# A change to a kernel

A Trainium2 kernel in raw Bass. Each change is traced through the code before it is run; then its result is given, and at the end why.

## The inputs

From the reference program:

~~~python
D_MODEL = 1024
BATCH = 1
SEQ = 2048
DEPTH = 1
D_MIX = D_MODEL
D_LRU = D_MIX // 2
D_HY = D_MIX - D_LRU
LRU_HEADS = 8
LRU_HEAD_DIM = D_LRU // LRU_HEADS
LRU_CONV = 4
LRU_C = 8.0
HY_ORDER = 2
HY_CONV = 3
HY_BANDS = 16
HY_EMB = 2 * HY_BANDS + 1
HY_FFN = 64
HY_FAST_DECAY_PCT = 0.3
HY_SLOW_DECAY_PCT = 1.5
HY_DECAY_TARGET = 1e-2
D_IN = 2 * D_LRU + (HY_ORDER + 1) * D_HY
N_GROUPS = 4
EXPERTS_PER_GROUP = 8
N_EXPERTS = N_GROUPS * EXPERTS_PER_GROUP
TOP_K = 2
D_EXPERT = D_MODEL // 2
MOE_BLOCK = 128
EPS = 1e-6
kernel_name = "hybrid_lru_hyena_hmoe_encoder"
~~~

The reference program's inputs, by name, type and shape:

~~~text
x: float32 [1, 2048, 1024]
norm_mix_g: float32 [1, 1024]
w_in: float32 [1, 1024, 2560]
lru_conv_w: float32 [1, 4, 512]
lru_conv_b: float32 [1, 512]
lru_wr_f: float32 [1, 8, 64, 64]
lru_br_f: float32 [1, 512]
lru_wi_f: float32 [1, 8, 64, 64]
lru_bi_f: float32 [1, 512]
lru_lambda_f: float32 [1, 512]
lru_wr_b: float32 [1, 8, 64, 64]
lru_br_b: float32 [1, 512]
lru_wi_b: float32 [1, 8, 64, 64]
lru_bi_b: float32 [1, 512]
lru_lambda_b: float32 [1, 512]
hy_conv_w: float32 [1, 3, 1536]
hy_conv_b: float32 [1, 1536]
hy_filt_w1: float32 [1, 33, 64]
hy_filt_b1: float32 [1, 64]
hy_filt_freq1: float32 [1, 64]
hy_filt_w2: float32 [1, 64, 64]
hy_filt_b2: float32 [1, 64]
hy_filt_freq2: float32 [1, 64]
hy_filt_w3: float32 [1, 64, 2048]
hy_skip: float32 [1, 2, 512]
grp_norm_lru_g: float32 [1, 512]
grp_norm_hy_g: float32 [1, 512]
w_out: float32 [1, 1024, 1024]
norm_ffn_g: float32 [1, 1024]
router_group_w: float32 [1, 1024, 4]
router_group_b: float32 [1, 4]
router_expert_w: float32 [1, 1024, 32]
router_expert_b: float32 [1, 32]
exp_w1: float32 [1, 32, 1024, 512]
exp_w3: float32 [1, 32, 1024, 512]
exp_w2: float32 [1, 32, 512, 1024]
norm_final_g: float32 [1024]
~~~

## The kernel

This version passes the check below. Parts that the changes do not touch are left out, as marked.

~~~python
import math
from contextlib import ExitStack
import numpy as np
import concourse.bass as bass
from concourse import mybir
from concourse.bass import ds
P = 128
SEQ, D = 2048, 1024
CH = 512
KC = D // P
CT = CH // P
NCHUNK = SEQ // 512
EPS = 1e-6
N = 2 * SEQ
R = 64
# ... lines 16 to 23 left out
IDX_COLS = LEAD + N_BLOCKS + 2
# ... lines 25 to 29 left out
    def __init__(self, eng, sem, base=0):
        self.eng, self.sem, self.base, self.n = eng, sem, base, 0
# ... lines 32 to 35 left out
BASE = 16
# ... lines 37 to 53 left out
def load_and_norm(nc, dram, hT, ident):
# ... lines 55 to 59 left out
    with ExitStack() as ctx:
        sb = lambda name, shape, dt=F32: ctx.enter_context(nc.sbuf_tensor(name, shape, dt))
        sem = PhaseSemaphores(nc, ctx)
# ... lines 63 to 68 left out
        tp = [[ctx.enter_context(nc.psum_tensor(f"tp{s}{b}", [P, 512], F32)) for b in range(2)] for s in range(2)]
        feats, w1, w2 = sb("feats", [33, SEQ]), sb("w1", [33, P]), sb("w2", [P, P])
        vec = sb("vec", [P, 4])
        arg, rnd, z1, zz = sb("arg", [P, SEQ]), sb("rnd", [P, SEQ]), sb("zf1", [P, SEQ]), sb("zz1", [P, SEQ])
        flat = [ctx.enter_context(nc.psum_tensor(f"flat{n}", [P, 512], F32)) for n in range(4)]
        par_in, w2_zero, mlp_mm, arg_ready, mlp_sin, zz_out = (sem(n) for n in ("mlp_in", "w2_zero", "mlp_mm", "arg_ready", "mlp_sin", "zz_out"))
        N_PAR = 13
        x_in = [sem(f"x_in{g}") for g in range(GROUPS)]
        gain_in, ident_in = sem("gain_in"), sem("ident_in")
        squares, steps, rstd_ready = sem("squares"), sem("n_steps"), sem("rstd_ready")
# ... lines 79 to 83 left out
        def _(sp):
            load = lambda dst, src: sp.dma_start(dst, src).then_inc(par_in, 16)
# ... lines 86 to 98 left out
            sp.dma_start(dram["ZZ"], zz[:, :]).then_inc(zz_out, 16)
# ... lines 100 to 104 left out
        def _(act):
# ... lines 106 to 115 left out
            act.activation(zz[0:R, :], arg[0:R, :], ACT.Sin).then_inc(mlp_sin, 1)
            act.activation(zz[R:P, 1:SEQ][:, ::-1], arg[R:P, 1:SEQ], ACT.Sin).then_inc(mlp_sin, 1)
            act.wait_ge(ms_ready, BASE + 1)
            act.activation(rstd[:, :], rstd[:, :], ACT.Sqrt).then_inc(rstd_ready, 1)
            with act.Fori(0, NT // 2) as it:
                for s in range(2):
                    i = it * 2 + s
                    act.wait_ge(tp_ready, BASE + i + 1)
                    for b in range(2):
                        last = act.activation(hT[:, 4 * b:4 * b + 4, ds(i * P, P)],
                                              tp[s][b].rearrange("p (k t) -> p k t", k=4), ACT.Copy)
                    last.then_inc(evacuated, 1)
        @block.vector
        def _(dve):
            step = Steps(dve, steps)
            def reduce_range(b, f):
                for n in range(4):
                    last = dve.tensor_scalar(arg[:, n * 512:(n + 1) * 512], flat[n][:, :], vec[:, b:b + 1], vec[:, f:f + 1], ALU.add, ALU.mult)
                step(last)
                step(dve.tensor_scalar(rnd[:, :], arg[:, :], 1.0 / (2 * math.pi), MAGIC, ALU.mult, ALU.add))
                step(dve.tensor_scalar(rnd[:, :], rnd[:, :], MAGIC, None, ALU.subtract))
                for part in (C1, C2, C3):
                    step(dve.scalar_tensor_tensor(out=arg[:, :], in0=rnd[:, :], scalar=-part, in1=arg[:, :], op0=ALU.mult, op1=ALU.add))
                dve.tensor_scalar(arg[:, :], arg[:, :], 3.1415925, -3.1415925, ALU.min, ALU.max).then_inc(arg_ready, 1)
            dve.memset(zz[R:P, 0:1], 0.0)
            dve.wait_ge(par_in, BASE + 16 * N_PAR)
# ... lines 142 to 147 left out
            step(dve.tensor_scalar(ssq[:, :], ssq[:, :], 1.0 / D, EPS, ALU.mult, ALU.add))
# ... lines 149 to 152 left out
            with dve.Fori(0, NT // 2) as it:
                for s in range(2):
                    i = it * 2 + s
                    dve.wait_ge(evacuated, BASE + i + 1)
                    dve.scalar_tensor_tensor(out=xn[:, s, :], in0=X[:, ds(i, 1), :].rearrange("p a d -> p (a d)"),
                                             scalar=rstd[:, ds(i, 1)], in1=gain[:, :],
                                             op0=ALU.mult, op1=ALU.mult).then_inc(xn_ready, 1)
        @block.tensor
        def _(pe):
            pe.wait_ge(par_in, BASE + 16 * N_PAR)
            for n in range(4):
                last = pe.matmul(flat[n][:, :], w1[:, :], feats[:, n * 512:(n + 1) * 512], start=True, stop=True)
            last.then_inc(mlp_mm, 1)
            pe.wait_ge(mlp_sin, BASE + 1)
            for n in range(4):
                last = pe.matmul(flat[n][:, :], w2[:, :], z1[:, n * 512:(n + 1) * 512], start=True, stop=True)
            last.then_inc(mlp_mm, 1)
            pe.wait_ge(ident_in, BASE + 16)
            with pe.Fori(0, NT // 2) as it:
                for s in range(2):
# ... lines 173 to 175 left out
                    for k in range(KC):
                        last = pe.transpose(tp[s][k // 4][:, (k % 4) * P:(k % 4 + 1) * P],
                                            xn[:, s, k * P:(k + 1) * P], ident[:, :])
                    last.then_inc(tp_ready, 1)
Q_CONV_W, Q_CONV_B, Q_BR, Q_BI, Q_LAM = 0, 4, (5, 7), (6, 8), (9, 10)
Q_HW, Q_HB, Q_GA, N_Q = 11, 20, 23, 25
def project_and_lru(nc, dram, hT, ident):
    with ExitStack() as ctx:
        sb = lambda name, shape, dt=F32: ctx.enter_context(nc.sbuf_tensor(name, shape, dt))
        sem = PhaseSemaphores(nc, ctx)
        W = sb("W", [P, 4, KC, P])
        xraw = sb("xraw", [P, 2 + SEQ + 1])
        xc = sb("xc", [P, SEQ])
# ... lines 189 to 195 left out
        WG = sb("WG", [P, 4, P])
        prow = sb("prow", [P, P])
        zero = sb("zero", [P, 256])
        PT = sb("PT", [P, N_Q, CT])
        par = sb("par", [P, N_Q])
        sp8 = sb("sp8", [P, 6, 8])
        pj = [ctx.enter_context(nc.psum_tensor(f"pj{n}", [P, 512], F32)) for n in range(4)]
        tp = [ctx.enter_context(nc.psum_tensor(f"tr{n}", [P, 512], F32)) for n in range(4)]
        w_in = [sem(f"w_in{k}") for k in range(5)]
        par_in, zeroed, pt_t, pt_ready, lam_exp = sem("par_in"), sem("zeroed"), sem("pt_t"), sem("pt_ready"), sem("lam_exp")
        wg_in, mm_done, evac, par_ready = sem("wg_in"), sem("mm_done"), sem("evac"), sem("par_ready")
# ... lines 207 to 210 left out
        steps, if_free, lam_ready = sem("p_steps"), sem("p_act"), sem("lam_ready")
        w_v = dram["w_in"].rearrange("o (k p) n -> p (o k) n", p=P)
        USES = 9
# ... lines 214 to 216 left out
        L_out = [dram["L"][w] for w in range(3)]
        FILLED = SEQ * 2 + LEAD * P
        FILL = (N_SLOTS - FILLED) // CT
        block = sem.begin()
        @block.sync
        def _(sp):
            rows = [("lru_conv_w", Q_CONV_W), ("lru_conv_b", Q_CONV_B), ("lru_br_f", 5), ("lru_bi_f", 6),
                    ("lru_br_b", 7), ("lru_bi_b", 8), ("lru_lambda_f", 9), ("lru_lambda_b", 10),
                    ("hy_conv_w", Q_HW), ("hy_conv_b", Q_HB), ("grp_norm_lru_g", Q_GA), ("grp_norm_hy_g", Q_GA + 1)]
            sp.wait_ge(zeroed, BASE + 1)
            for name, q in rows:
                a = dram[name]
                v = a.rearrange("o j (r p) -> (o j r) p", p=P) if len(a.shape) == 3 else a.rearrange("o (r p) -> (o r) p", p=P)
                sp.dma_start(prow[q * CT:q * CT + v.shape[0], :], v).then_inc(par_in, 16)
            def load_w(k, c):
                _, col, slot, _ = tiles[k]
                sp.dma_start(W[:, slot, :, :], w_v[:, :, ds(c * P + col, P)]).then_inc(w_in[k], 16)
            def load_gates(c):
                for g, name in enumerate(gates):
                    for h in range(2):
                        src = dram[name].rearrange("o h i j -> (o h) i j")[ds(c * 2 + h, 1), :, :]
                        sp.dma_start(WG[R * h:R * h + R, g, R * h:R * h + R], src.rearrange("a i j -> (a i) j")).then_inc(wg_in, 16)
            def mm_of(c, use):
                sp.wait_ge(mm_done, BASE + c * (4 * USES) + 4 * (use + 1))
                sp.sem_inc(sp_passed, 1)
            def store_tiles(c, which):
                sp.wait_ge(tr_evac, BASE + c * 12 + 4 * (which + 1) + 4)
                sp.sem_inc(sp_passed, 1)
                sp.dma_start(L_out[which][:, :, ds(c * P, P)], tst[:, :, :]).then_inc(tst_out, 16)
# ... lines 246 to 248 left out
            def fill(c):
                rows = dram["YB"][ds(c * FILL + FILLED, FILL), :]
                sp.dma_start(rows.rearrange("(p b) (a n) -> p (b a) n", p=P, n=256),
                             zero[:, :].unsqueeze(1).broadcast_to([P, FILL // P * 4, 256])).then_inc(filled, 16)
            def iteration(c, more):
                mm_of(c, U_X)
                load_w(3, c)
                fill(c)
# ... lines 257 to 261 left out
                    mm_of(c, U_X1)
                    load_w(2, c + 1)
                store_tiles(c, 0)
                if more:
                    mm_of(c, U_X2)
                    load_w(0, c + 1)
                store_tiles(c, 1)
                if more:
                    mm_of(c, U_G)
                    load_w(4, c + 1)
                store_tiles(c, 2)
                sp.wait_ge(y_ready, BASE + c + 1)
                sp.dma_start(dram["YT"][:, :, ds(c, 1), :].rearrange("t p c n -> p t (c n)"),
                             T[1].rearrange("p (t n) -> p t n", n=P)).then_inc(y_out, 16)
            with sp.Fori(0, CT - 1) as c:
                iteration(c, True)
            iteration(CT - 1, False)
            sp.wait_ge(tst_out, BASE + 16 * 3 * CT)
            sp.wait_ge(y_out, BASE + 16 * CT)
            sp.wait_ge(filled, BASE + 16 * CT)
# ... lines 282 to 289 stand in the diff
            pe.transpose(tp[0][:, 0:P], prow[:, :], ident[:, :]).then_inc(pt_t, 1)
            pe.wait_ge(pt_ready, BASE + 1)
            def fill(c, use, lhs, rhs, n_k, need=None):
                for n in range(NCHUNK):
                    pe.wait_ge(evac, BASE + c * (4 * USES) + 4 * use + n + 1)
# ... lines 295 to 300 stand in the diff
                fill(c, use, lambda j: W[:, slot, j, :], lambda j, n: hT[:, j, n * 512:(n + 1) * 512], KC)
            def transposes(c, which, slot):
                pe.wait_ge(hc_ready, BASE + c * 3 + which + 1)
                v = hc[:, slot, :].rearrange("p (q l) -> p l q", l=NT)
                for b in range(4):
                    pe.wait_ge(tr_evac, BASE + c * 12 + 4 * which + b + 1)
                    for q in range(4):
                        last = pe.transpose(tp[b][:, q * P:(q + 1) * P], v[:, 4 * b + q], ident[:, :])
                    last.then_inc(tr_done, 1)
            with pe.Fori(0, CT) as c:
                project(c, 0)
                project(c, 1)
# ... lines 313 to 319 stand in the diff
                transposes(c, 1, 1)
                project(c, 4)
                transposes(c, 2, 0)
        @block.scalar
        def _(act):
            act.wait_ge(pt_ready, BASE + 1)
            act.activation(sp8[:, 0, :], sp8[:, 0, :], ACT.Exp, scale=-1.0).then_inc(lam_exp, 1)
            act.sem_inc(evac, 4)
            act.sem_inc(tr_evac, 4)
            act.wait_ge(lam_ready, BASE + 1)
            def evacuate(c, use, out, func=ACT.Copy, bias=None):
                for n in range(NCHUNK):
                    act.wait_ge(mm_done, BASE + c * (4 * USES) + 4 * use + n + 1)
                    if bias is None:
                        ins = act.activation(out(n), pj[n][:, :], func)
                    else:
                        ins = act.activation(out(n), pj[n][:, :], func, bias=bias)
                    ins.then_inc(evac, 1)
            def evacuate_transposes(c, which):
                act.wait_ge(tst_out, BASE + c * 48 + 16 * which)
                for b in range(4):
                    act.wait_ge(tr_done, BASE + c * 12 + 4 * which + b + 1)
                    act.activation(tst[:, 4 * b:4 * b + 4, :], tp[b].rearrange("p (t n) -> p t n", n=P), ACT.Copy).then_inc(tr_evac, 1)
            with act.Fori(0, CT) as c:
# ... lines 344 to 353 left out
                for d in range(2):
                    act.wait_ge(evac, BASE + c * (4 * USES) + 4 * (U_R[d] + 1) + 4)
# ... lines 356 to 369 left out
        def _(dve):
            step = Steps(dve, steps)
# ... lines 372 to 374 left out
            step(dve.tensor_copy(PT[:, :, :].rearrange("p q c -> p (q c)"), tp[0][:, 0:N_Q * CT]))
# ... lines 376 to 378 left out
            dve.tensor_tensor(sp8[:, 0, :], sp8[:, 1, :], sp8[:, 2, :], ALU.add).then_inc(pt_ready, 1)
            dve.wait_ge(lam_exp, BASE + 1)
            step(dve.tensor_scalar(sp8[:, 2, :], sp8[:, 0, :], 2.0, None, ALU.add))
# ... lines 382 to 385 left out
            for odd in range(15, 0, -2):
                step(dve.tensor_tensor(sp8[:, 4, :], sp8[:, 4, :], sp8[:, 3, :], ALU.mult))
                step(dve.tensor_scalar(sp8[:, 4, :], sp8[:, 4, :], 1.0 / odd, None, ALU.add))
            step(dve.tensor_tensor(sp8[:, 4, :], sp8[:, 4, :], sp8[:, 2, :], ALU.mult))
            step(dve.scalar_tensor_tensor(out=sp8[:, 4, :], in0=sp8[:, 4, :], scalar=2.0, in1=sp8[:, 1, :], op0=ALU.mult, op1=ALU.add))
# ... lines 391 to 393 left out
            def conv(step, out, raw, taps, q_w, stride, q_b, done):
                step(dve.tensor_scalar(out, raw[:, 0:SEQ], par[:, q_w:q_w + 1], par[:, q_b:q_b + 1], ALU.mult, ALU.add))
                for j in range(1, taps):
                    q = q_w + j * stride
                    ins = dve.scalar_tensor_tensor(out=out, in0=raw[:, j:j + SEQ], scalar=par[:, q:q + 1], in1=out,
                                                   op0=ALU.mult, op1=ALU.add)
# ... lines 400 to 402 left out
            with dve.Fori(0, CT) as c:
                step = Steps(dve, steps, c * PER_C + 27)
                dve.wait_ge(hc_ready, BASE + c * 3)
                dve.tensor_copy(par[:, :], PT[:, :, ds(c, 1)].rearrange("p q c -> p (q c)")).then_inc(par_ready, 1)
                dve.wait_ge(par_ready, BASE + c + 1)
                def hyena_conv(which, slot, use):
                    dve.wait_ge(evac, BASE + c * (4 * USES) + 4 * (use + 1) + 4)
                    dve.wait_ge(tr_done, BASE + c * 12 + (4 if which == 2 else 0))
                    conv(step, hc[:, slot, :], hraw[:, slot, :], 3, Q_HW + which, 3, Q_HB + which, hc_ready)
                def lru(d):
                    step(dve.reciprocal(Q[d][:, :], Q[d][:, :]))
                    step(dve.tensor_tensor(I[d][:, :], I[d][:, :], xc[:, :], ALU.mult))
# ... lines 415 to 417 left out
                    step(dve.tensor_scalar(Q[d][:, :], Q[d][:, :], 2.0, -1.0, ALU.mult, ALU.add))
                    o = slice(None, None, -1) if d else slice(None)
                    step(dve.tensor_tensor_scan(T[d][:, o], Q[d][:, o], I[d][:, o], 0.0, ALU.mult, ALU.add))
                dve.wait_ge(evac, BASE + c * (4 * USES) + 8)
                conv(step, xc[:, :], xraw, 4, Q_CONV_W, 1, Q_CONV_B, xc_ready)
                hyena_conv(0, 0, U_V)
                for d in range(2):
                    dve.wait_ge(tanh_ready, BASE + c * 2 + d + 1)
                    dve.tensor_scalar(Q[d][:, :], T[d][:, :], 1.0, None, ALU.add).then_inc(q1_ready, 1)
                dve.wait_ge(xc_ready, BASE + c + 1)
                dve.wait_ge(q1_ready, BASE + c * 2 + 2)
                lru(0)
                dve.sem_inc(if_free, 1)
                hyena_conv(1, 1, U_X1)
                lru(1)
                step(dve.tensor_tensor(T[0][:, :], T[0][:, :], T[1][:, :], ALU.add))
                hyena_conv(2, 0, U_X2)
                dve.wait_ge(evac, BASE + c * (4 * USES) + 4 * (U_G + 1) + 4)
                dve.tensor_tensor(T[1].rearrange("p (l q) -> p q l", q=P), T[0].rearrange("p (q l) -> p q l", l=NT),
                                  G.rearrange("p (q l) -> p q l", l=NT), ALU.mult).then_inc(y_ready, 1)
                n_steps = step.n
            assert n_steps == PER_C, n_steps
def filters(nc, dram, invn, cur):
    L = R // 2
    with ExitStack() as ctx:
        sb = lambda name, shape, dt=F32: ctx.enter_context(nc.sbuf_tensor(name, shape, dt))
        sem = PhaseSemaphores(nc, ctx)
        w3 = sb("w3", [P, 2, 512])
# ... lines 446 to 453 stand in the diff
        ka = sb("ka", [P, 2, 2, 512])
        kst = sb("kst", [P, 2, 2, 2, 512])
# ... lines 456 to 466 stand in the diff
            load = lambda dst, src: sp.dma_start(dst, src).then_inc(par_in, 16)
            load(zz[:, :], dram["ZZ"])
            for h in range(2):
                load(w3[R * h:R * h + R, :, :], dram["hy_filt_w3"].rearrange("o i (d r c) -> (o i) d r c", d=2, r=2)[:, h])
            load(fa[:, :], dram["fa_filter"])
            with sp.Fori(0, L // 4) as it:
                for s in range(4):
                    sp.wait_ge(k_ready, BASE + it * 8 + 2 * s - 6)
                    sp.dma_start(dec[:, s, :], dram["decay"][:, ds(it * 4 + s, 1), :].rearrange("p a c -> p (a c)")).then_inc(dec_in[s], 16)
                sp.dma_start(cur[:, ds(it * 2, 2), :], dram["L"][0][:, ds(it * 2, 2), :]).then_inc(cur_in, 16)
            sp.wait_ge(cur_in, BASE + 16 * (L // 4))
# ... lines 478 to 514 stand in the diff
                    pe.wait_ge(kst_ready, BASE + j * 2 + o - 3)
                    pe.matmul(pa[s % 2][o][:, :], fa[:, :], kt[:, s, o, :], start=True, stop=True).then_inc(fa_done, 1)
            generate(0, 0)
            with pe.Fori(0, L // 4 - 1) as it:
                for s in range(4):
                    generate(it * 4 + s + 1, s + 1)
                    transform(it * 4 + s, s)
            for s in range(4):
                if s < 3:
                    generate(L - 4 + s + 1, s + 1)
                transform(L - 4 + s, s)
            pe.wait_ge(summed, BASE + 1 + 8 * (L // 4))
            for o in range(2):
                last = pe.matmul(pk[0][o][:, :], ones[:, :], acc[:, o, :], start=True, stop=True)
# ... lines 529 to 564 stand in the diff
            dve.reciprocal(invn[:, :, :], acc[:, :, :]).then_inc(inv_ready, 1)
def conv_forward(nc, dram, o, cur, skip, stage):
    with ExitStack() as ctx:
        sb = lambda name, shape, dt=F32: ctx.enter_context(nc.sbuf_tensor(f"{name}_{o}", shape, dt))
        sem = PhaseSemaphores(nc, ctx, f"_a{o}")
        fa = sb("faz", [P, 2, P])
        pa = [[ctx.enter_context(nc.psum_tensor(f"za_{o}_{s}{h}", [P, 512], F32)) for h in range(2)] for s in range(4)]
        fa_in, skip_in, mm, evac, stored = sem("fa_in"), sem("skip_in"), sem("mm"), sem("evac"), sem("stored")
        block = sem.begin()
        @block.sync
        def _(sp):
            sp.dma_start(fa[:, :, :], dram["fa_signal"]).then_inc(fa_in, 16)
            sp.dma_start(skip[:, :], dram["hy_skip"].rearrange("a o c -> (a o) c")[o].partition_broadcast(P)).then_inc(skip_in, 16)
        @block.tensor
        def _(pe):
            pe.wait_ge(fa_in, BASE + 16)
            with pe.Fori(0, NT // 4) as it:
                for s in range(4):
                    for h in range(2):
                        pe.wait_ge(evac, BASE + it * 8 + 2 * s + h - 7)
                        pe.matmul(pa[s][h][:, :], fa[:, h, :], cur[:, ds(it * 4 + s, 1), :].rearrange("p a c -> p (a c)"),
                                  start=True, stop=True).then_inc(mm, 1)
        @block.scalar
        def _(act):
            with act.Fori(0, NT // 4) as it:
                for s in range(4):
                    for h in range(2):
                        act.wait_ge(mm, BASE + it * 8 + 2 * s + h + 1)
                        act.activation(stage[:, h, ds(it * 4 + s, 1), :].rearrange("p a c -> p (a c)"), pa[s][h][:, :], ACT.Copy).then_inc(evac, 1)
                act.wait_ge(evac, BASE + it * 8 + 8)
                four = lambda a: a[:, :, ds(it * 4, 4), :].rearrange("p h l c -> p h (l c)")
# ... lines 596 to 598 left out
        def _(pool):
            pool.wait_ge(skip_in, BASE + 16)
            with pool.Fori(0, NT) as t:
                pool.wait_ge(mm, BASE + t * 2 + 2)
                tile = cur[:, ds(t, 1), :].rearrange("p a c -> p (a c)")
                pool.tensor_tensor(tile, tile, skip[:, :], ALU.mult)
def conv_blocks(nc, dram, o, gate):
    with ExitStack() as ctx:
        sb = lambda name, shape, dt=F32: ctx.enter_context(nc.sbuf_tensor(f"{name}_{o}", shape, dt))
        sem = PhaseSemaphores(nc, ctx, f"_b{o}")
# ... lines 609 to 621 left out
        def _(sp):
            with sp.Fori(0, HALF // 4) as it:
                for s in range(4):
                    j = it * 4 + s
                    sp.wait_ge(inv, BASE + it * 4 + s - 3)
                    sp.dma_start(mats[:, s, :, :], dram["mats"][ds(j, 1)].rearrange("a p m n -> (a p) m n")).then_inc(landed[s], 16)
                    for dst, src in ((zin, SA), (kin, KA)):
                        sp.dma_start(dst[:, s, :], src[ds(j, 1)].rearrange("a n c -> (a n) c")).then_inc(landed[s], 16)
                sp.dma_start(gate[:, ds(it * 2, 2), :], dram["L"][1 + o][:, ds(it * 2, 2), :]).then_inc(gate_in, 16)
            sp.wait_ge(gate_in, BASE + 16 * (HALF // 4))
        @block.tensor
        def _(pe):
            with pe.Fori(0, HALF // 4) as it:
# ... lines 635 to 651 left out
        def _(act):
            with act.Fori(0, HALF // 4) as it:
                def signal(s):
                    act.wait_ge(fwd, BASE + it * 12 + 3 * s + 1)
                    act.wait_ge(uv_ready, BASE + it * 8 + 2 * s - 2)
                    act.activation(zs[:, s % 2, :], pz[s % 2][:, :], ACT.Copy).then_inc(zs_ready, 1)
                def result(s):
                    act.wait_ge(stored[s], BASE + it * 16)
                    act.wait_ge(inv, BASE + it * 4 + s + 1)
                    act.activation(qo[:, s, :], pq[s % 2][:, :], ACT.Copy).then_inc(q_evac, 1)
                    act.wait_ge(q_evac, BASE + it * 4 + s + 1)
                    act.dma_start(SI[ds(it * 4 + s, 1)].rearrange("a n c -> (a n) c"), qo[:, s, :]).then_inc(stored[s], 16)
# ... lines 664 to 671 left out
        def _(dve):
            with dve.Fori(0, HALF // 4) as it:
# ... lines 674 to 679 left out
def conv_inverse(nc, dram, o, cur, stage, gate, invn, rB, ident):
    with ExitStack() as ctx:
        sb = lambda name, shape, dt=F32: ctx.enter_context(nc.sbuf_tensor(f"{name}_{o}", shape, dt))
        sem = PhaseSemaphores(nc, ctx, f"_c{o}")
# ... lines 684 to 690 left out
        tp = [ctx.enter_context(nc.psum_tensor(f"pt_{o}_{s}", [P, 512], F32)) for s in range(2)]
# ... lines 692 to 694 left out
        tile = lambda t, a=cur: a[:, ds(t, 1), :].rearrange("p a c -> p (a c)")
# ... lines 696 to 703 left out
        def _(pe):
# ... lines 705 to 710 left out
            def transposes(t, s):
                pe.wait_ge(gated, BASE + t + 1)
                pe.wait_ge(zt_ready, BASE + t - 1)
                for q in range(4):
                    last = pe.transpose(tp[s % 2][:, q * P:(q + 1) * P], zn[:, s, q * P:(q + 1) * P], ident[:, :])
                last.then_inc(tr, 1)
# ... lines 717 to 723 left out
        def _(pool):
            with pool.Fori(0, NT // 4) as it:
                for s in range(4):
                    pool.wait_ge(scaled, BASE + it * 4 + s + 1)
                    pool.tensor_tensor(y[:, s, :], y[:, s, :], tile(it * 4 + s), ALU.add).then_inc(added, 1)
        @block.vector
        def _(dve):
# ... lines 731 to 750 left out
            if o == 1:
                dve.wait_ge(squared, BASE + NT)
                dve.tensor_scalar(ssq[:, :], ssq[:, :], 1.0 / CH, EPS, ALU.mult, ALU.add).then_inc(ms, 1)
                dve.wait_ge(ms, BASE + 1)
                dve.reciprocal(rB[:, :], ssq[:, :]).then_inc(ms, 1)
        if o == 1:
            @block.scalar
            def _(act):
                with act.Fori(0, NT // 4) as it:
                    for q in range(4):
# ... lines 761 to 763 left out
                        act.activation(junk[:, :], zn[:, q, :], ACT.Square, accum_out=ssq[:, ds(t, 1)]).then_inc(squared, 1)
                        act.wait_ge(tr, BASE + t + 1)
                        act.wait_ge(stored[s], BASE + (t - s) * 8)
                        act.activation(zt[:, s, :], tp[s][:, :], ACT.Copy).then_inc(zt_ready, 1)
                        act.wait_ge(zt_ready, BASE + t + 1)
                        act.dma_start(dram["YT"][ds(t, 1), :, 4:8, :].rearrange("a p c n -> (a p) (c n)"), zt[:, s, :]).then_inc(stored[s], 16)
# ... lines 770 to 829 left out
def output_projection(nc, dram, LG, gAB, rB, ident):
    NL = N_GROUPS + N_EXP
    with ExitStack() as ctx:
        sb = lambda name, shape, dt=F32: ctx.enter_context(nc.sbuf_tensor(name, shape, dt))
        sem = PhaseSemaphores(nc, ctx)
# ... lines 835 to 874 left out
        def _(sp):
# ... lines 876 to 892 left out
            with sp.Fori(1, NT // 4) as it:
                for s in range(4):
                    sp.wait_ge(x2_ready, BASE + it * 8 + 2 * s - 6)
                    sp.dma_start(yt[:, s, :, :], dram["YT"][ds(it * 4 + s, 1)].rearrange("a p k n -> (a p) k n")).then_inc(y_in[s], 16)
                    sp.wait_ge(x2_ready, BASE + it * 8 + 2 * s - 2)
                    sp.dma_start(xt[:, s % 2, :], x_t[ds(it * 4 + s, 1)].rearrange("a p d -> (a p) d")).then_inc(x_in[s % 2], 16)
        @block.gpsimd
        def _(pool):
            pool.memset(rw[:, :, :], 0.0).then_inc(rw_zero, 1)
            pool.memset(ones[:, :], 1.0).then_inc(rw_zero, 1)
            with pool.Fori(0, NT // 2) as it:
                for s in range(2):
                    t = it * 2 + s
                    pool.wait_ge(sq_ready, BASE + t + 1)
                    pool.tensor_tensor(sq[:, s, 0:256], sq[:, s, 0:256], sq[:, s, 256:512], ALU.add).then_inc(sum1, 1)
                    pool.wait_ge(sum1, BASE + t + 1)
                    pool.tensor_tensor(sq[:, s, 0:128], sq[:, s, 0:128], sq[:, s, 128:256], ALU.add).then_inc(sum2, 1)
        @block.tensor
        def _(pe):
            pe.wait_ge(rw_zero, BASE + 2)
            def half(t, q, banks, k0, done, free):
                pe.wait_ge(free, BASE + t * 2)
                pe.wait_ge(y_split, BASE + t + 1)
                for c in range(2):
                    for k in range(k0, k0 + 4):
                        for i, (y, w) in enumerate(((y_hi, wo_hi), (y_hi, wo_lo), (y_lo, wo_hi))):
                            last = pe.matmul(banks[c][:, :], y[:, q % 2, k, :], w[:, k, c * 512:(c + 1) * 512],
                                             start=(k == k0 and i == 0), stop=(k == k0 + 3 and i == 2))
                    last.then_inc(done, 1)
            def transposes(t, s):
                pe.wait_ge(h_ready, BASE + t + 1)
                pe.wait_ge(hT_ready, BASE + t * 2)
                for k in range(KC):
                    last = pe.transpose(pt[k // 4][:, (k % 4) * P:(k % 4 + 1) * P], h[:, s, k * P:(k + 1) * P], ident[:, :])
                    if k % 4 == 3:
                        last.then_inc(tr, 1)
            def logits(t):
                pe.wait_ge(hT_ready, BASE + t * 2 + 2)
                pe.wait_ge(lg_ready, BASE + t)
                for k in range(KC):
                    last = pe.matmul(pl[:, 0:P], hT[:, k, :], rw[:, k, :], start=(k == 0), stop=(k == KC - 1))
                last.then_inc(lg_mm, 1)
            def step(t, q, behind=2, ahead=True):
                s = q % 2
                pe.wait_ge(sum2, BASE + t + 1)
                pe.wait_ge(rA_ms, BASE + t)
                pe.matmul(psq[:, 0:P], sq[:, s, 0:P], ones[:, :], start=True, stop=True).then_inc(ssq_mm, 1)
                if not behind:
                    pe.wait_ge(w_ready, BASE + KC // 2)
                half(t, q, pA, 0, projA, xa_ready)
                if not behind:
                    pe.wait_ge(w_ready, BASE + KC)
                if behind > 1:
                    logits(t - 2)
                half(t, q, pB, 4, projB, x2_ready)
                if behind:
                    transposes(t - 1, 1 - s)
# ... lines 950 to 954 left out
        def _(act):
            def squares(t, q):
# ... lines 957 to 961 left out
                act.activation(y_hi[:, s, :, :], yt[:, q, :, :], ACT.Copy).then_inc(y_rounded, 1)
            def turned(t, s):
                for b in range(2):
                    act.wait_ge(tr, BASE + t * 2 + b + 1)
                    act.wait_ge(lg_mm, BASE + t)
                    act.activation(hT[:, 4 * b:4 * b + 4, :], pt[b].rearrange("p (k n) -> p k n", k=4), ACT.Copy).then_inc(hT_ready, 1)
                act.dma_start(dram["H2"][ds(t * P, P), :], h[:, s, :]).then_inc(h_out[s], 16)
            def step(t, q, behind=2, ahead=True):
                s = q % 2
                act.wait_ge(rA_ms, BASE + t + 1)
                act.activation(st[:, s, 2:3], st[:, s, 1:2], ACT.Sqrt).then_inc(rA_ready, 1)
                if ahead:
                    squares(t + 1, (q + 1) % 4)
                if behind:
                    turned(t - 1, 1 - s)
                act.wait_ge(x2_ready, BASE + t * 2 + 2)
                act.dma_start(dram["X2"][ds(t, 1)].rearrange("a p d -> (a p) d"), X2[:, q, :]).then_inc(x2_out[q], 16)
                act.wait_ge(s2_ready, BASE + t)
                act.activation(junk[:, :], X2[:, q, :], ACT.Square, accum_out=st[:, s, 4:5]).then_inc(s2_ready, 1)
                act.wait_ge(ms2, BASE + t + 1)
                act.activation(st[:, s, 6:7], st[:, s, 5:6], ACT.Sqrt).then_inc(rs2, 1)
# ... lines 983 to 990 left out
        def _(dve):
            def root(t, s, col, src, width, first, done):
                dve.tensor_scalar(st[:, s, col:col + 1], src, 1.0 / width, EPS, ALU.mult, ALU.add).then_inc(first, 1)
                dve.wait_ge(first, BASE + t + 1)
                dve.reciprocal(st[:, s, col + 1:col + 2], st[:, s, col:col + 1]).then_inc(done, 1)
            def add_bias(t):
                dve.wait_ge(lg_mm, BASE + t + 1)
                dve.tensor_tensor(LG[:, ds(t, 1), :].rearrange("p a n -> p (a n)"), pl[:, 0:NL], rb[:, :], ALU.add).then_inc(lg_ready, 1)
# ... lines 999 to 1003 left out
            def step(t, q, behind=2, ahead=True):
                s = q % 2
                dve.wait_ge(ssq_mm, BASE + t + 1)
                dve.wait_ge(rA_ready, BASE + t - 1)
                root(t, s, 0, psq[:, 0:1], CH, rA_first, rA_ms)
                dve.wait_ge(rA_ready, BASE + t + 1)
                dve.wait_ge(x_in[s], BASE + (t - s) * 8 + 16)
                for c in range(2):
                    dve.wait_ge(projA, BASE + t * 2 + c + 1)
                    dve.scalar_tensor_tensor(out=xt[:, s, c * 512:(c + 1) * 512], in0=pA[c][:, :], scalar=st[:, s, 2:3],
                                             in1=xt[:, s, c * 512:(c + 1) * 512], op0=ALU.mult, op1=ALU.add).then_inc(xa_ready, 1)
                if ahead:
                    split(t + 1, (q + 1) % 4)
                if behind > 1:
                    add_bias(t - 2)
                for c in range(2):
                    dve.wait_ge(projB, BASE + t * 2 + c + 1)
                    dve.wait_ge(xa_ready, BASE + t * 2 + 2)
                    dve.wait_ge(x2_out[q], BASE + (t - q) * 4)
                    dve.scalar_tensor_tensor(out=X2[:, q, c * 512:(c + 1) * 512], in0=pB[c][:, :], scalar=rB[:, ds(t, 1)],
                                             in1=xt[:, s, c * 512:(c + 1) * 512], op0=ALU.mult, op1=ALU.add).then_inc(x2_ready, 1)
                dve.wait_ge(s2_ready, BASE + t + 1)
                root(t, s, 4, st[:, s, 4:5], D, ms2_first, ms2)
                dve.wait_ge(rs2, BASE + t + 1)
                dve.wait_ge(h_out[s], BASE + (t - s) * 8)
                dve.wait_ge(tr, BASE + t * 2 - 2)
                dve.scalar_tensor_tensor(out=h[:, s, :], in0=X2[:, q, :], scalar=st[:, s, 6:7],
                                         in1=gain[:, :], op0=ALU.mult, op1=ALU.mult).then_inc(h_ready, 1)
# ... lines 1032 to 1044 left out
def route(nc, dram, LG, gates, slots, idx, nblk, ident):
    NL = N_GROUPS + N_EXP
    FAR = 99.0
    with ExitStack() as ctx:
        sb = lambda name, shape, dt=F32: ctx.enter_context(nc.sbuf_tensor(name, shape, dt))
        sem = PhaseSemaphores(nc, ctx)
# ... lines 1051 to 1054 left out
        zero = sb("zero6", [P, IDX_COLS], I32)
# ... lines 1056 to 1069 left out
        pp, pt = ctx.enter_context(nc.psum_tensor("pp", [P, 512], F32)), ctx.enter_context(nc.psum_tensor("ptot", [P, 512], F32))
        pr = ctx.enter_context(nc.psum_tensor("prows", [P, 512], F32))
        c_in, steps, e_ready, exp_done, M_ready, counted = (sem(n) for n in ("c_in", "r_steps", "e_ready", "exp_done", "M_ready", "counted"))
        filled, slots_ready, zeroed, rows_in, rows_ready, rows_t = (sem(n) for n in ("filled", "slots_ready", "zeroed6", "rows_in", "rows_ready", "rows_t"))
# ... lines 1074 to 1076 left out
        def _(sp):
            for dst, name in ((tri, "tri"), (ones, "ones"), (pos8, "pos8"), (thr, "thr"), (tok, "tok")):
                sp.dma_start(dst[:, :], dram[name]).then_inc(c_in, 16)
            sp.wait_ge(zeroed, BASE + 1)
            sp.dma_start(dram["slot_tok"].rearrange("(p b) o -> p (b o)", p=P), zero[:, :]).then_inc(filled, 16)
# ... lines 1082 to 1084 left out
        def _(pool):
            pool.memset(zero[:, :], 0).then_inc(zeroed, 1)
# ... lines 1087 to 1110 left out
        def _(dve):
# ... lines 1112 to 1134 left out
            dve.tensor_tensor(Ms[:, :, :], flat[0], flat[1], ALU.add).then_inc(M_ready, 1)
# ... lines 1136 to 1165 left out
def experts(nc, dram, nblk, idx, ident):
    with ExitStack() as ctx:
        sb = lambda name, shape, dt=F32: ctx.enter_context(nc.sbuf_tensor(name, shape, dt))
        sem = PhaseSemaphores(nc, ctx)
# ... lines 1170 to 1183 left out
        px, py = [bank("px0"), bank("px1")], [bank("pyy0"), bank("pyy1")]
# ... lines 1185 to 1217 left out
        def _(pool):
            def gather(B):
                pool.tensor_copy(cur[:, :], idx[:, ds(B + LEAD, 1)]).then_inc(idx_ready, 1)
# ... lines 1221 to 1236 left out
        def _(pe):
# ... lines 1238 to 1244 left out
            def transpose_x(B):
                pe.wait_ge(xg_in, B * 16 + 16)
                for h in range(2):
                    pe.wait_ge(xlo_ready, BASE + B * 2 + h - 1)
                    for k in range(4 * h, 4 * h + 4):
                        last = pe.transpose(px[h][:, (k % 4) * P:(k % 4 + 1) * P], xg[:, k * P:(k + 1) * P], ident[:, :])
                    last.then_inc(trx, 1)
            def transpose_a():
                for k in range(FT):
                    last = pe.transpose(pta[:, k * P:(k + 1) * P], a[:, k * P:(k + 1) * P], ident[:, :])
                last.then_inc(tra, 1)
# ... lines 1256 to 1359 left out
        sb = lambda name, shape, dt=F32: ctx.enter_context(nc.sbuf_tensor(name, shape, dt))
        sem = PhaseSemaphores(nc, ctx)
# ... lines 1362 to 1431 left out
            def step(t, q, ahead=True):
                if ahead:
                    add_expert(t + 1, (q + 1) % 4, 0)
                root(t, q)
                if ahead:
                    add_expert(t + 1, (q + 1) % 4, 1)
                scale(t, q)
# ... lines 1439 to 1457 left out
        sb = lambda stack, name, shape, dt=F32: stack.enter_context(nc.sbuf_tensor(name, shape, dt))
# ... lines 1459 to 1505 left out
~~~

## The check

Each version is built for the chip and then run in the instruction-level simulator with its race detector on. The run must end, and the outputs must be finite and agree with the reference within bounds. A version can fail by a data race, a semaphore race, a deadlock, NaN or inf, wrong values, a read of memory that it has not written, or a refusal by the build. The simulator fills memory that was never written with NaN and refuses most reads of bytes that still belong to an earlier tile.

## Change 1, to the kernel above

~~~diff
--- before.py
+++ after.py
@@ -282,8 +282,7 @@
         @block.gpsimd
         def _(pool):
             pool.memset(prow[:, :], 0.0)
-            pool.memset(zero[:, :], 0.0)
-            pool.memset(WG[:, :, :], 0.0).then_inc(zeroed, 1)
+            pool.memset(zero[:, :], 0.0).then_inc(zeroed, 1)
         @block.tensor
         def _(pe):
             pe.wait_ge(par_in, BASE + 16 * 12)
@@ -295,6 +294,15 @@
                     for k in range(n_k):
                         last = pe.matmul(pj[n][:, :], lhs(k), rhs(k, n), start=(k == 0), stop=(k == n_k - 1))
                     last.then_inc(mm_done, 1)
+            def gate_heads(c, g):
+                def head(h, n):
+                    rows = slice(R * h, R * h + R)
+                    return pe.matmul(pj[n][rows, :], WG[rows, g, rows], xc[rows, n * 512:(n + 1) * 512], start=True, stop=True)
+                for n in range(NCHUNK):
+                    pe.wait_ge(evac, BASE + c * (4 * USES) + 4 * (2 + g) + n + 1)
+                    head(n % 2, n)
+                for n in range(NCHUNK):
+                    head(1 - n % 2, n).then_inc(mm_done, 1)
             def project(c, k):
                 _, _, slot, use = tiles[k]
                 pe.wait_ge(w_in[k], BASE + c * 16 + 16)
@@ -313,7 +321,7 @@
                 pe.wait_ge(xc_ready, BASE + c + 1)
                 pe.wait_ge(wg_in, BASE + c * (16 * 8) + 16 * 8)
                 for g in range(4):
-                    fill(c, 2 + g, lambda j, g=g: WG[:, g, :], lambda j, n: xc[:, n * 512:(n + 1) * 512], 1)
+                    gate_heads(c, g)
                 project(c, 2)
                 transposes(c, 0, 0)
                 project(c, 3)
@@ -446,8 +454,6 @@
         fa = sb("fa", [P, P])
         ones = sb("ones", [P, P])
         zz = sb("zz", [P, SEQ])
-        zb = sb("zb", [P, 4, P])
-        mask = sb("mask", [P, 2, R])
         dec = sb("dec", [P, 4, 512])
         kt = sb("kt", [P, 4, 2, 512])
         acc = sb("acc", [P, 2, 512])
@@ -456,11 +462,12 @@
         pk = [[ctx.enter_context(nc.psum_tensor(f"pk{s}{o}", [P, 512], F32)) for o in range(2)] for s in range(2)]
         pa = [[ctx.enter_context(nc.psum_tensor(f"pa{s}{o}", [P, 512], F32)) for o in range(2)] for s in range(2)]
         par_in = sem("f_in")
-        steps, dec_in, zb_ready, kgen, k_ready = sem("f_steps"), [sem(f"dec_in{s}") for s in range(4)], sem("zb_ready"), sem("kgen"), sem("k_ready")
+        steps, dec_in, kgen, k_ready = sem("f_steps"), [sem(f"dec_in{s}") for s in range(4)], sem("kgen"), sem("k_ready")
         fa_done, kst_ready, kst_out, norm_mm, inv_ready = sem("fa_done"), sem("kst_ready"), [sem(f"kst_out{i}") for i in range(2)], sem("norm_mm"), sem("inv_ready")
-        summed, mask_ready, abs_ready = sem("summed"), sem("mask_ready"), sem("abs_ready")
+        summed, abs_ready = sem("summed"), sem("abs_ready")
         cur_in = sem("cur_in")
         N_PAR = 4
+        zview = zz.rearrange("p (q l) -> p l q", l=L)
         block = sem.begin()
         @block.sync
         def _(sp):
@@ -478,37 +485,25 @@
         @block.gpsimd
         def _(pool):
             pool.memset(ones[:, :], 1.0)
-            pool.wait_ge(par_in, BASE + 16 * N_PAR)
-            pool.wait_ge(mask_ready, BASE + 1)
             pool.memset(acc[:, :, :], 0.0).then_inc(summed, 1)
-            view = zz.rearrange("p (q l) -> p l q", l=L)
-            def spread(j, s):
-                pool.wait_ge(kgen, BASE + j * 2 - 6)
-                pool.tensor_tensor(zb[:, s % 4, :].rearrange("p (h q) -> p h q", h=2),
-                                   view[:, ds(j, 1), :].broadcast_to([P, 2, R]), mask[:, :, :], ALU.mult).then_inc(zb_ready, 1)
-            def add_up(j, s):
-                for o in range(2):
-                    pool.wait_ge(abs_ready, BASE + j * 2 + o + 1)
-                    pool.wait_ge(summed, BASE + j * 2 + 1)
-                    pool.tensor_tensor(acc[:, o, :], acc[:, o, :], ka[:, s % 2, o, :], ALU.add).then_inc(summed, 1)
-            spread(0, 0)
-            spread(1, 1)
-            with pool.Fori(0, L // 4 - 1) as it:
+            with pool.Fori(0, L // 4) as it:
                 for s in range(4):
-                    spread(it * 4 + s + 2, s + 2)
-                    add_up(it * 4 + s, s)
-            for s in range(4):
-                if s < 2:
-                    spread(L - 4 + s + 2, s + 2)
-                add_up(L - 4 + s, s)
+                    for o in range(2):
+                        pool.wait_ge(abs_ready, BASE + it * 8 + 2 * s + o + 1)
+                        pool.wait_ge(summed, BASE + it * 8 + 2 * s + o)
+                        pool.tensor_tensor(acc[:, o, :], acc[:, o, :], ka[:, s % 2, o, :], ALU.add).then_inc(summed, 1)
         @block.tensor
         def _(pe):
             pe.wait_ge(par_in, BASE + 16 * N_PAR)
             def generate(j, s):
-                pe.wait_ge(zb_ready, BASE + j + 1)
+                def direction(h, o):
+                    rows = slice(R * h, R * h + R)
+                    return pe.matmul(pk[s % 2][o][rows, :], zview[rows, ds(j, 1), :].rearrange("p a q -> p (a q)"), w3[rows, o, :], start=True, stop=True)
                 pe.wait_ge(k_ready, BASE + j * 2 - 2)
-                for o in range(2):
-                    pe.matmul(pk[s % 2][o][:, :], zb[:, s % 4, :], w3[:, o, :], start=True, stop=True).then_inc(kgen, 1)
+                direction(0, 0)
+                direction(1, 1)
+                direction(1, 0).then_inc(kgen, 1)
+                direction(0, 1).then_inc(kgen, 1)
             def transform(j, s):
                 for o in range(2):
                     pe.wait_ge(k_ready, BASE + j * 2 + o + 1)
@@ -529,36 +524,44 @@
             last.then_inc(norm_mm, 1)
         @block.scalar
         def _(act):
-            with act.Fori(0, L // 4) as it:
-                for pair in range(2):
+            def magnitude(j, s):
+                for o in range(2):
+                    act.wait_ge(k_ready, BASE + j * 2 + o + 1)
+                    act.wait_ge(summed, BASE + j * 2 + o - 2)
+                    act.activation(ka[:, s % 2, o, :], kt[:, s % 4, o, :], ACT.Abs).then_inc(abs_ready, 1)
+            def keep(it, s):
+                pair = s // 2
+                if s % 2 == 0:
                     act.wait_ge(kst_out[pair], BASE + it * (16 * 2))
-                    for s in (2 * pair, 2 * pair + 1):
-                        for o in range(2):
-                            act.wait_ge(fa_done, BASE + it * 8 + 2 * s + o + 1)
-                            act.activation(kst[:, pair, o, s % 2, :], pa[s % 2][o][:, :], ACT.Copy).then_inc(kst_ready, 1)
+                for o in range(2):
+                    act.wait_ge(fa_done, BASE + it * 8 + 2 * s + o + 1)
+                    act.activation(kst[:, pair, o, s % 2, :], pa[s % 2][o][:, :], ACT.Copy).then_inc(kst_ready, 1)
+                if s % 2 == 1:
                     act.wait_ge(kst_ready, BASE + it * 8 + 4 * pair + 4)
                     for o in range(2):
                         act.dma_start(dram["KA"][o][:, ds(it * 4 + 2 * pair, 2), :], kst[:, pair, o, :, :]).then_inc(kst_out[pair], 16)
+            magnitude(0, 0)
+            with act.Fori(0, L // 4 - 1) as it:
+                for s in range(4):
+                    magnitude(it * 4 + s + 1, s + 1)
+                    keep(it, s)
+            for s in range(4):
+                if s < 3:
+                    magnitude(L - 4 + s + 1, s + 1)
+                keep(L // 4 - 1, s)
             for pair in range(2):
                 act.wait_ge(kst_out[pair], BASE + 16 * 2 * (L // 4))
         @block.vector
         def _(dve):
             step = Steps(dve, steps)
-            step(dve.memset(mask[:, :, :], 0.0))
-            for h in range(2):
-                last = dve.memset(mask[R * h:R * h + R, h, :], 1.0)
-            last.then_inc(mask_ready, 1)
             with dve.Fori(0, L // 4) as it:
                 for s in range(4):
                     dve.wait_ge(dec_in[s], BASE + it * 16 + 16)
                     for o in range(2):
                         dve.wait_ge(kgen, BASE + it * 8 + 2 * s + o + 1)
                         dve.wait_ge(fa_done, BASE + it * 8 + 2 * s + o - 7)
+                        dve.wait_ge(abs_ready, BASE + it * 8 + 2 * s + o - 7)
                         dve.tensor_tensor(kt[:, s, o, :], pk[s % 2][o][:, :], dec[:, s, :], ALU.mult).then_inc(k_ready, 1)
-                        dve.wait_ge(k_ready, BASE + it * 8 + 2 * s + o + 1)
-                        dve.wait_ge(summed, BASE + it * 8 + 2 * s + o - 2)
-                        dve.scalar_tensor_tensor(out=ka[:, s % 2, o, :], in0=kt[:, s, o, :], scalar=-1.0, in1=kt[:, s, o, :],
-                                                 op0=ALU.mult, op1=ALU.max).then_inc(abs_ready, 1)
             dve.wait_ge(norm_mm, BASE + 1)
             for o in range(2):
                 step(dve.tensor_scalar(acc[:, o, :], pk[0][o][:, :], EPS, None, ALU.add))
~~~

### Trace

1. Hunks in order.
 - LRU Pool block: drops `memset(WG)`; `zeroed` moves to the `zero` memset.
 - LRU PE block: adds `gate_heads` (banks `pj[0..3]`, `WG`, `xc`, `evac`, `mm_done`).
 - LRU loop: four `fill` calls become `gate_heads(c, g)`.
 - Filter buffers and semaphores: drops `zb`, `mask`, `zb_ready`, `mask_ready`; adds `zview`.
 - Filter Pool: drops `spread`; the add loop waits on `abs_ready` and, with a new count, on `summed` (`acc`, `ka`).
 - Filter PE: `generate` makes four half matmuls into `pk`.
 - Filter ACT: adds `magnitude` (`kt` to `ka`) and splits out `keep`.
 - Filter DVE: drops the mask and the absolute value; adds an `abs_ready` wait.

2. Is a cleared part of `WG` still read? The loads write `WG[R * h:R * h + R, g, R * h:R * h + R]`, and `head` reads `WG[rows, g, rows]` with `rows = slice(R * h, R * h + R)`. Only written diagonal blocks are read, after `wg_in` reaches 128 more per `c`. `prow` is cleared before `zero` on the same queue, each core works through its own share in order, and the instruction signals only when all eight cores are done, so `zeroed` covers both.

3. Gate matmuls. K=64 and M=64; for h=1 the operands start at partition 64 and so does the output, so the tile positions are (0,0) and (64,64). Both are legal starts. Order for one gate: (h0,b0), (h1,b1), (h0,b2), (h1,b3), then (h1,b0), (h0,b1), (h1,b2), (h0,b3). Each half writes its own two quadrants, and the `start=True` zero region is bank × written quadrants, so neither half disturbs the other. The Trainium skill's TensorE page states that matmuls start and complete in program order, so the increment on the second half of bank n covers its first half. Neighbouring matmuls use different banks.

4. Can the four early `evac` waits block? For c=0, g=0 they are BASE+9..12. ACT adds 4 at the start, and uses 0 and 1 add 8 more, giving 12. They depend only on the preceding use, whose four `mm_done` increments are already issued. Mid loop, g=2 waits for 17..20: 4 + 16 = 20 after uses 0 to 3. The last gate, g=3, waits up to 24, supplied by use 4. Each gate still gives four `mm_done` in n order. No cycle.

5. Filter `generate`. `L=32`, so `zview` is [128, 32, 64], and `zview[rows, ds(j,1), :]` merges a size-1 dim with q at step 32: 64 columns on 64 partitions. The old product used `zb` with `mask` equal to 1 where partition half and column half match. Hence the output half h was the sum over partition half h only, which is what the new half matmuls compute. `zz`, both halves of `w3` and `fa` are the four loads behind `par_in`.

6. `kgen`: the order is (h0,o0), (h1,o1), (h1,o0)+1, (h0,o1)+1. The first count completes bank o0 and the second completes o1. DVE waits 2j+o+1, which matches. Reuse of `pk[s % 2]` waits `k_ready` ≥ 2j-2, the end of j-2. DVE reading o0 while PE writes o1 touches two banks.

7. `kt` reuse. DVE at j writes slot j%4, last read by `transform(j-4)` and `magnitude(j-4)`. The needed counts are 2(j-4)+o+1 = 2j+o-7 for both `fa_done` and `abs_ready`, and both waits stand there. At j=4, o=0 they ask for 1; at j=31, o=1 for 56. Correct.

8. `ka` reuse. `magnitude(j)` overwrites `ka[j%2, o]`, read by add number 2(j-2)+o. With the memset as count 1, that add makes `summed` 2j+o-2, the value waited on. At j=2, o=0 this is 2: memset plus add 0. Correct.

9. Deadlock of the filter phase. ACT runs magnitude 0, then magnitude j+1 and keep j; PE runs generate 0, then generate j+1 and transform j. Magnitude j+1 needs `k_ready` 2j+3+o, which comes from generate j+1 and DVE; DVE needs only work of j-3. Its `summed` need, 2j+o, reaches back to adds of j-1. Keep j needs transform j, which needs `kst_ready` 2j+o-3 from keep j-2. The epilogue covers j=29..31 and keep 28..31. No cycle. The `kst_out` waits, it*32 per pair, are unchanged in value.

10. Pool add loop. Number the adds m = 8·it+2·s+o. Lines: `pool.memset(acc[:, :, :], 0.0).then_inc(summed, 1)`, then `pool.wait_ge(summed, BASE + it * 8 + 2 * s + o)` and an add that reads and writes `acc[:, o, :]`. The memset brings `summed` to BASE+1, add m to BASE+m+2.
 - m=2: waits BASE+2, reached by add 0, which last wrote `acc[:,0]`. Good.
 - m=1: waits BASE+1, reached by the memset. Good.
 - m=63: waits BASE+63, reached by add 61. Good.
 - m=0: waits BASE+0. `summed` starts at BASE, since PE's final wait is BASE+1+64 for one memset and 64 adds. The wait is already met before the memset finishes.
 The old line waited `BASE + j * 2 + 1`, which is BASE+1 for j=0.

11. Is add 0 ordered behind the memset another way? It also waits `abs_ready` ≥ BASE+1, from `magnitude(0, 0)`. That waits `k_ready` ≥ BASE+1 and `summed` ≥ BASE-2. `k_ready` comes from DVE after `dec_in`, `kgen` and waits below BASE; `kgen` comes from PE after `par_in` and `k_ready` ≥ BASE-2. Nothing in that chain waits for the Pool memset.

12. Does the Pool queue itself order them? Both instructions cover all 128 partitions, so each Q7 core reads what that core wrote. The skill's GPSIMD page says that completion gates what waits on the semaphore and does not hold back the next Pool instruction; its measured stale case is a read of another core's partitions, so it does not settle this one. The kernel gives evidence: `pool.wait_ge(sum1, BASE + t + 1)` stands between two Pool adds on the same partitions, and ACT waits `s2_ready` before it rewrites its own `junk`. Same-engine dependencies are kept by semaphores here. On the chip the real gap is long, so values would probably be right; a check by ordering sees read and write of `acc[:, 0, :]` after the memset with no edge.

13. Finish of the phase: PE waits `summed` ≥ BASE+65 before it reads `acc` and `ones`; DVE rewrites `acc` after `norm_mm`. The skill's ScalarE page lists `abs` as a filler function in every table set, and `ACT.Abs` here has SBUF operands. These hold.

14. Weighing: the half matmuls, the `kt`/`ka` counts and the pipeline order hold. One fault remains, the first add into `acc[:, 0, :]`, whose wait is one short of the memset. It lacks an edge on every schedule, so the forecast is a data race on `acc`; the doubt is whether the detector accepts Pool's own order for the same partitions.

Verdict before the run: it fails with a data race (chance of passing: 30 in 100).

### Result

The version was refused by the build.

~~~text
AssertionError: a register-held lhsT / LDWEIGHTS address is not supported with float32 operands
  line 495, in filters: @block.tensor
  line 515, in _: generate(it * 4 + s + 1, s + 1)
  line 503, in generate: direction(0, 0)
  line 501, in direction: return pe.matmul(pk[s % 2][o][rows, :], zview[rows, ds(j, 1), :].rearrange("p a q -> p (a q)"), w3[rows, o, :], start=True, stop=True)
~~~

## Trying a fix

The build refuses `direction(0, 0)` because a float32 lhsT may not have a register-held address. The change passes `zview[rows, ds(j, 1), :]` as lhsT. `generate(0, 0)` has a constant j and passed; the refused call is `generate(it * 4 + s + 1, s + 1)`, whose j comes from `Fori`. The old lhsT `zb[:, s % 4, :]` had a fixed slot. The repair supplies such a slot: Pool, which filled the old `zb`, copies the 64 columns unmasked, so the half matmuls stay. `kgen` guards slot reuse and `zb_ready` the read. The lhsT slices of `WG` are static. The patch also mends the fault of steps 10 and 14: add 0 waits `summed` at BASE+0, below the memset's BASE+1.

~~~diff
--- before.py
+++ after.py
@@ -455,4 +455,5 @@
         ones = sb("ones", [P, P])
         zz = sb("zz", [P, SEQ])
+        zb = sb("zb", [P, 4, R])
         dec = sb("dec", [P, 4, 512])
         kt = sb("kt", [P, 4, 2, 512])
@@ -468,4 +469,5 @@
         cur_in = sem("cur_in")
         N_PAR = 4
+        zb_ready = sem("zb_ready")
         zview = zz.rearrange("p (q l) -> p l q", l=L)
         block = sem.begin()
@@ -487,10 +489,23 @@
             pool.memset(ones[:, :], 1.0)
             pool.memset(acc[:, :, :], 0.0).then_inc(summed, 1)
-            with pool.Fori(0, L // 4) as it:
+            pool.wait_ge(par_in, BASE + 16 * N_PAR)
+            def spread(j, s):
+                pool.wait_ge(kgen, BASE + j * 2 - 6)
+                pool.tensor_copy(zb[:, s % 4, :], zview[:, ds(j, 1), :].rearrange("p a q -> p (a q)")).then_inc(zb_ready, 1)
+            def add_up(j, s):
+                for o in range(2):
+                    pool.wait_ge(abs_ready, BASE + j * 2 + o + 1)
+                    pool.wait_ge(summed, BASE + j * 2 + 1)
+                    pool.tensor_tensor(acc[:, o, :], acc[:, o, :], ka[:, s % 2, o, :], ALU.add).then_inc(summed, 1)
+            spread(0, 0)
+            spread(1, 1)
+            with pool.Fori(0, L // 4 - 1) as it:
                 for s in range(4):
-                    for o in range(2):
-                        pool.wait_ge(abs_ready, BASE + it * 8 + 2 * s + o + 1)
-                        pool.wait_ge(summed, BASE + it * 8 + 2 * s + o)
-                        pool.tensor_tensor(acc[:, o, :], acc[:, o, :], ka[:, s % 2, o, :], ALU.add).then_inc(summed, 1)
+                    spread(it * 4 + s + 2, s + 2)
+                    add_up(it * 4 + s, s)
+            for s in range(4):
+                if s < 2:
+                    spread(L - 4 + s + 2, s + 2)
+                add_up(L - 4 + s, s)
         @block.tensor
         def _(pe):
@@ -499,5 +514,6 @@
                 def direction(h, o):
                     rows = slice(R * h, R * h + R)
-                    return pe.matmul(pk[s % 2][o][rows, :], zview[rows, ds(j, 1), :].rearrange("p a q -> p (a q)"), w3[rows, o, :], start=True, stop=True)
+                    return pe.matmul(pk[s % 2][o][rows, :], zb[rows, s % 4, :], w3[rows, o, :], start=True, stop=True)
+                pe.wait_ge(zb_ready, BASE + j + 1)
                 pe.wait_ge(k_ready, BASE + j * 2 - 2)
                 direction(0, 0)
~~~

The lhsT address is now fixed by `s % 4`. Slot j % 4 is rewritten at `kgen` 2j-6, after both counts of j-4, and read at `zb_ready` j+1. Pool fills two steps ahead of its adds, so magnitude j+1, which needs adds only of j-1, closes no cycle. Add 0 now waits for the memset. `zb` takes half its former space. The remaining risk is a fault in the half matmuls or the ACT order that the build refusal hid. Chance of passing: 80 in 100.

The patched version passed the check.

The run confirms that the build accepts the fixed slot and that the half matmuls and ACT order pass behind it; the patched version was not run on a chip. The patch cures the fault for the check, but gives up the removal of `zb` and of the Pool staging. The wait for add 0 was not tested alone. Its new count also holds each o=0 add behind the preceding add, which `acc[:, 0, :]` does not need.

## Why change 1 failed

The rule comes from the build's message: a float32 stationary operand needs an address that is fixed when the kernel is built. `zz` takes the default `dt=F32`, so its view falls under that rule. Before the change the register index stood only in Pool's read of `zz`, and PE indexed its stationary operand by the Python number `s % 4`.

On a chip. The build refuses this version, so no program exists and nothing reaches a chip.

The trace in hindsight. Step 5 went wrong. It treated the slice of `zview` as a shape question, 64 columns at step 32, and took for granted that the address could be a register. The printed code gave the warning: elsewhere PE holds lhsT static (`W[:, slot, j, :]`, `fa[:, h, :]`) and puts `ds(it * 4 + s, 1)` only on the moving operand, as in `conv_forward`, while the removed `spread` staged the register-indexed slice first.

Step 14 carries the same error: it counts the half matmuls as sound and names the add into `acc[:, 0, :]` as the one remaining fault.

The missing edge in step 10 is arithmetically right. Whether the race detector reports it was not shown, since the build refused the failing version. The patched version does not have it: `add_up` awaits `summed` at `BASE + j * 2 + 1`, BASE+1 for add 0, which only the memset supplies first.

To carry over. When a change drops a staging copy and feeds a loop-indexed slice straight to a matmul, check which operand it becomes: a float32 lhsT indexed by a `Fori` register is refused by this build, though a register-indexed moving operand stands in the passing code.
